# A change to a kernel

A Trainium2 kernel in raw Bass. Each change is traced through the code before it is run; then its result is given, and at the end why.

## The inputs

From the reference program:

~~~python
D_MODEL = 1024
BATCH = 1
SEQ = 128
DEPTH = 2
DEC_BATCH = 1
DEC_SEQ = 256
PAST_LEN = 128
GRID_W = 64
CHUNK = 128
EPS = 1e-6
A_GROUPS = 8
A_GROUP_DIM = 64
A_WIDTH = A_GROUPS * A_GROUP_DIM
B_HEADS = 8
B_QK_DIM = 64
B_V_DIM = 2 * B_QK_DIM
B_QK_WIDTH = B_HEADS * 2 * B_QK_DIM
B_WIDTH = B_HEADS * B_V_DIM
ROPE_THETA = 10000.0
ROPE_AXIS_DIM = B_QK_DIM // 2
ROPE_FREQS = ROPE_AXIS_DIM // 2
C_GROUPS = 4
C_GROUP_DIM = 128
C_WIDTH = C_GROUPS * C_GROUP_DIM
N_BRANCHES = 3
SPLIT_SIZES = (A_WIDTH, A_WIDTH, B_QK_WIDTH, B_QK_WIDTH, B_WIDTH, C_WIDTH, N_BRANCHES * D_MODEL)
IN_COLS = A_WIDTH * 2 + B_QK_WIDTH * 2 + B_WIDTH + C_WIDTH + N_BRANCHES * D_MODEL
N_EXPERTS = 16
N_EXPERT_GROUPS = 4
EXPERTS_PER_GROUP = N_EXPERTS // N_EXPERT_GROUPS
TOP_K = 2
D_EXPERT = 512
kernel_name = "hybrid_flow_prefix_diffattn_gmlp_fnet_moe"
_drawn_inputs = setup_inputs
def setup_inputs(seed: int = 0) -> dict:
    key = jax.random.key(seed)
    ks = iter(jax.random.split(key, 40))
    f32 = jnp.float32
    def nrm(shape, scale=1.0):
        return jax.random.normal(next(ks), shape, f32) * scale
    D = D_MODEL
    return {
        'x_prompt': nrm((BATCH, SEQ, D)),
        'x_sample': nrm((DEC_BATCH, DEC_SEQ, D)),
        'cache_k': nrm((DEC_BATCH, DEPTH, PAST_LEN, B_HEADS, 2 * B_QK_DIM)),
        'cache_v': nrm((DEC_BATCH, DEPTH, PAST_LEN, B_HEADS, B_V_DIM)),
        'c': nrm((DEC_BATCH, D)),
        'c_ctx': nrm((D,)),
        'w_mod': nrm((DEPTH, D, 6 * D), 0.1 * D ** -0.5),
        'b_mod': nrm((DEPTH, 6 * D), 0.02),
        'norm1_w': 1.0 + nrm((DEPTH, D), 0.02),
        'norm2_w': 1.0 + nrm((DEPTH, D), 0.02),
        'w_in': nrm((DEPTH, D, IN_COLS), D ** -0.5),
        'a_norm_w': 1.0 + nrm((DEPTH, A_WIDTH), 0.02),
        'a_w_s': nrm((DEPTH, A_GROUPS, CHUNK, CHUNK), CHUNK ** -0.5),
        'a_b_s': 1.0 + nrm((DEPTH, A_GROUPS, CHUNK), 0.1),
        'q_norm_w': 1.0 + nrm((DEPTH, B_QK_DIM), 0.02),
        'k_norm_w': 1.0 + nrm((DEPTH, B_QK_DIM), 0.02),
        'lambda_qk': nrm((DEPTH, 4, B_QK_DIM), 0.1),
        'subln_w': 1.0 + nrm((DEPTH, B_V_DIM), 0.02),
        'w_br_a': nrm((DEPTH, A_WIDTH, D), A_WIDTH ** -0.5),
        'w_br_b': nrm((DEPTH, B_WIDTH, D), B_WIDTH ** -0.5),
        'w_br_c': nrm((DEPTH, C_WIDTH, D), C_WIDTH ** -0.5),
        'w_out': nrm((DEPTH, D, D), D ** -0.5),
        'router_w': nrm((D, N_EXPERTS), D ** -0.5),
        'router_b': nrm((N_EXPERTS,), 0.01),
        'w_e_gate': nrm((DEPTH, N_EXPERTS, D, D_EXPERT), D ** -0.5),
        'w_e_up': nrm((DEPTH, N_EXPERTS, D, D_EXPERT), D ** -0.5),
        'w_e_down': nrm((DEPTH, N_EXPERTS, D_EXPERT, D), D_EXPERT ** -0.5),
    }
def setup_inputs(seed=0):
    import zlib
    import numpy as np
    out = dict(_drawn_inputs(seed))
    spreads = {}
    factors = {'cache_k': 3.346,
     'cache_v': 2.938,
     'norm1_w': 2.834,
     'norm2_w': 8.0,
     'a_norm_w': 8.0,
     'a_b_s': 8.0,
     'q_norm_w': 8.0,
     'k_norm_w': 2.8,
     'lambda_qk': 8.0,
     'subln_w': 8.0,
     'router_b': 6.254}
    for name, (base, spread) in spreads.items():
        noise = np.random.default_rng([zlib.crc32(name.encode()), seed]).standard_normal(out[name].shape)
        drawn = base * np.exp(spread * noise) if base else spread * noise
        out[name] = __import__('jax').numpy.asarray(drawn.astype(out[name].dtype))
    for name, factor in factors.items():
        out[name] = (out[name] * factor).astype(out[name].dtype)
    return out
~~~

## The kernel

This version passes the check below. Parts that the changes do not touch are left out, as marked.

~~~python
import math
import concourse.bass as bass
from concourse import mybir
F32 = mybir.dt.float32
F32R = mybir.dt.float32r
I32 = mybir.dt.int32
ACT = mybir.ActivationFunctionType
ALU = mybir.AluOpType
AX = mybir.AxisListType
P = 128
DEPTH = 2
D = 1024
NT = 3
T = NT * P
KD = D // P
W = 512
# ... lines 17 to 19 left out
DQ = 64
EPS = 1e-6
NE = 16
# ... lines 23 to 28 stand in the diff
W_IN_ORDER = [0, 1, 8, 2, 3, 4, 5, 6, 7]
BRANCHES = [("a", 0, 4), ("c", 2, 4), ("b", 1, 8)]
PAIRS_W_IN = 4 * len(W_IN_ORDER)
PAIRS_BR = sum(2 * (4 + s // 2) for _, _, s in BRANCHES)
PAIRS_OUT = 8
PAIRS_DENSE = PAIRS_W_IN + PAIRS_BR + PAIRS_OUT
# ... lines 35 to 43 stand in the diff
        USES.append(("gate", _g, _h, 4))
        USES.append(("br", _name, _h, _s // 2))
USES += [("out", 0, h, 4) for h in range(2)]
# ... lines 47 to 57 left out
R_NORM2 = R_MERGED + KD
R_BACK = R_NORM2 + KD
R_LOGITS = R_BACK + 4 * NT
# ... lines 61 to 67 stand in the diff
    acc_ready=len(USES), evac_act=N_IN + 6, evac_dve=8,
    v_sumsq=1, v_meansq=1, v_root=1, vn_done=1, ya_tok=1, ya_hi=4, ya_ready=4,
    yc_hi=4, yc_ready=4, dft_copied=4,
    qk_sumsq=6, qk_meansq=1, qk_root=1, qk_normed=1, rope_ready=1,
    lam_exp=1, lam_dot=1, lam_ready=1,
    qkT_acc=HEADS, qT_done=HEADS, kT_done=HEADS, score_acc=2 * HEADS, score_max=3 * HEADS,
    exp_done=3 * HEADS, diff_done=3 * HEADS, aT_acc=2 * HEADS, aT_copied=2 * HEADS,
# ... lines 75 to 86 stand in the diff
OVER_STEPS = dict(pe=14, act=10, dve=18, dma=16 * 6)
SLOT_BASE = 0
def build(nc, io):
    sems = {}
    def sem(name):
        if name not in sems:
            sems[name] = nc.alloc_semaphore(name)
        return sems[name]
    def at(name, l, k):
        return l * PER[name] + CREDIT.get(name, 0) + k
    top = [(nc.sbuf_base + 63) // 64 * 64]
    def place(name, shape, dt, offset=None):
        size = 4 * math.prod(shape[1:])
        if offset is None:
            offset = top[0]
            top[0] += (size + 31) // 32 * 32
        return nc.alloc_sbuf_tensor_at(name, shape, dt, offset=offset)
    def room(size):
        offset = top[0]
        top[0] += size
# ... lines 107 to 116 stand in the diff
    uv = place("uv", [P, NT, 2 * W], F32, r_uv)
    merged = place("merged", [P, NT, D], F32, r_uv)
    xn = place("xn", [P, NT, D], F32, r_uv)
    qk = place("qk", [P, HEADS, 2, NT, P], F32, r_qk)
    ybT = place("ybT", [P, HEADS, 2, T], F32R, r_qk)
# ... lines 122 to 147 left out
    eaT = place("eaT", [P, 2, 4, P], F32R, r_uv + 8192)
    h2 = place("h2", [P, 2, NT, D], F32R, r_qk)
    y = place("y", [P, NT, D], F32, r_vv)
    pick = place("pick", [P, NT, P], F32R, r_f)
    pickT = place("pickT", [P, 2, NT, P], F32R, r_f + 1536)
    oe = place("oe", [P, 2, D], F32R, r_ya)
    sg = place("sg", [P, W], F32, r_kc)
    ae = place("ae", [P, W], F32, r_kc + 2048)
# ... lines 156 to 158 left out
    iota = place("iota", [P, P], F32)
# ... lines 160 to 186 left out
    slot = place("slot", [P, NT, NE], F32)
    mask = place("mask", [P, NT, NE], F32)
    gate = place("gate", [P, NT, NE], F32)
# ... lines 190 to 192 left out
    ps = nc.alloc_psum_tensor("ps", [P, 8, W], F32)
# ... lines 194 to 197 left out
    w_eg = io["w_e_gate"].rearrange("l e k n -> (l e k) n")
    w_eu = io["w_e_up"].rearrange("l e k n -> (l e k) n")
    w_ed = io["w_e_down"].rearrange("l e k n -> (l e k) n")
    class Chain:
        def __init__(self, eng, name):
            self.eng, self.sem, self.n = eng, nc.alloc_semaphore(name), 0
        def link(self, ins):
            self.n += 1
            ins.then_inc(self.sem, 1)
            self.eng.wait_ge(self.sem, self.n)
    def over_at(eng, e, b, k):
        return e * (2 * OVER_STEPS[eng]) + ((b - 1) * OVER_STEPS[eng] + k)
    def second_pass(eng, l, turn):
        eng.wait_ge(sem("flag_ready"), at("flag_ready", l, 1))
        over = eng.value_load(flag[0:1, 0:1], min_val=0, max_val=1)
        with eng.If(over > 0):
            with eng.Fori(0, NE) as e:
                for b in (1, 2):
# ... lines 216 to 236 stand in the diff
        for t in range(NT):
            src = io["x_prompt"][0, :, :] if t == 0 else io["x_sample"][0, (t - 1) * P:t * P, :]
            sp.dma_start(x[:, t, :], src).then_inc(sem("x_in"), 16)
        for l in range(DEPTH):
# ... lines 241 to 245 left out
            for kind, which, half, pairs in USES:
                for k in range(pairs // 2):
                    if kind == "in":
                        load(l, c, w_in, l * D + k * W, which * W)
                    elif kind == "gate":
                        load(l, c, w_in, l * D + k * W, IN_COLS - 3 * D + which * D + half * W)
                    elif kind == "br":
                        load(l, c, w_br[which], l * pairs * 2 * P + k * W, half * W)
                    else:
# ... lines 255 to 267 stand in the diff
                    src = (w_eg, w_eg, w_eu, w_eu, w_ed, w_ed)[i]
                    row = (l * NE + e) * (D if i < 4 else W) + (i % 2 * W if i < 4 else 0)
                    col = 0 if i < 4 else (i % 2) * W
                    sp.dma_start(raw[:, 0, :, :], src[bass.ds(row, 4 * P), col:col + W].rearrange("(k p) n -> p k n", p=P)
                                 ).then_inc(sem(f"over_dma{l}"), 16)
            second_pass(sp, l, turn)
        sp.wait_ge(sem("x_ready"), at("x_ready", DEPTH - 1, 1))
        for t in range(NT):
            dst = io["y_prompt"][0, :, :] if t == 0 else io["y_sample"][0, (t - 1) * P:t * P, :]
            sp.dma_start(dst, x[:, t, :]).then_inc(sem("y_out"), 16)
        sp.wait_ge(sem("y_out"), 16 * NT)
    def tensor_program(pe):
        T3 = ((0, 0), (0, 1), (1, 0))
        def mm3(out, act_hl, w_hl, start, stop):
            for n, (i, j) in enumerate(T3):
                ins = pe.matmul(out, act_hl[i], w_hl[j], start=start and n == 0, stop=stop and n == 2)
            return ins
# ... lines 285 to 294 stand in the diff
        pe.wait_ge(sem("const_in"), 16 * N_CONST)
        transpose(ps[:, 0, 0:16], crow[:, :]).then_inc(sem("crow_acc"), 1)
        pe.sem_inc(sem("pair_used"), CREDIT["pair_used"])
        pe.wait_ge(sem("cs_ready"), 2)
        for l in range(DEPTH):
            for n in range(MOD_BLOCKS):
                if n >= 2:
                    pe.wait_ge(sem("modrow_done"), at("modrow_done", l, n - 1))
                elif l > 0:
                    pe.wait_ge(sem("comb_done"), at("comb_done", l - 1, 6 * NE))
                for q in range(4):
# ... lines 306 to 312 left out
                    last.then_inc(sem("pair_used"), 1)
# ... lines 314 to 359 left out
                            pe.wait_ge(sem("evac_dve"), at("evac_dve", l, prev + 1 - act_done(prev + 1)))
# ... lines 361 to 394 left out
                            pe.sem_inc(sem("pair_used"), 1)
                        else:
                            last.then_inc(sem("pair_used"), 1)
# ... lines 398 to 521 left out
            for t in range(NT):
                for half in range(2):
                    for s, src in enumerate((hTh, hTl)):
                        out = aux_start(r)
                        if r == R_BACK:
                            pe.wait_ge(sem("hT_ready"), at("hT_ready", l, 2 * KD))
# ... lines 528 to 543 left out
                    pe.matmul(out[:, t * NE:(t + 1) * NE], tri[:, 0 if s == t else 1, :], mask[:, s, :],
                              start=s == 0, stop=s == t)
            for s in range(NT):
# ... lines 547 to 622 stand in the diff
                def wait_dve(k):
                    pe.wait_ge(over_dve, over_at("dve", e, b, k))
                def chunk(i):
                    wait_dve(OVER_DVE[f"c{i}"])
                    for k in range(4):
                        s = (xeT if i < 4 else eaT)
# ... lines 629 to 633 left out
                wait_dve(OVER_DVE["pick"])
# ... lines 635 to 651 left out
                for c in range(6):
                    wait_dve(OVER_DVE["out_lo"] if c < 2 else OVER_DVE["part"] + c - 2)
# ... lines 654 to 658 left out
    def scalar_program(act):
        chain = Chain(act, "act_chain")
        link = chain.link
        def hi(l, p):
            c = p // 2
            act.wait_ge(landed[c % RAW], chunk_at(l, c))
            act.wait_ge(sem("pair_used"), at("pair_used", l, p - RING + 1))
            s = 2 * (p % 2)
            act.activation(wh[:, p % RING, :, :], raw[:, c % RAW, s:s + 2, :], ACT.Copy
                           ).then_inc(sem("hi_done"), 1)
# ... lines 669 to 671 left out
        for dst, src in const_loads():
            act.dma_start(dst, src).then_inc(sem("const_in"), 16)
        act.wait_ge(sem("const_in"), 16 * N_CONST)
        act.wait_ge(sem("crow_acc"), 1)
        act.activation(csil[:, :], ps[:, 0, 0:16], ACT.Silu).then_inc(sem("csil_done"), 1)
        act.wait_ge(sem("csil_done"), 1)
        for g in range(2):
            act.activation(cs[:, :, g], csil[:, 8 - 8 * g:16 - 8 * g], ACT.Copy).then_inc(sem("cs_hi"), 1)
        act.activation(rwh[:, :, :], rw[:, :, :], ACT.Copy).then_inc(sem("cs_hi"), 1)
        for l in range(DEPTH):
            act.wait_ge(sem("x_ready"), at("x_ready", l, 0))
# ... lines 683 to 744 left out
            done = [PAIRS_MOD + 3]
# ... lines 746 to 749 left out
            def evac(u):
                kind, which, half, _ = USES[u]
# ... lines 752 to 754 left out
                src = ps[:, base:base + NT, :]
# ... lines 756 to 849 left out
            for h in range(HEADS):
                act.wait_ge(sem("qkT_acc"), at("qkT_acc", l, h + 1))
                act.activation(qT[:, :], ps[:, 6, 0:T], ACT.Copy).then_inc(sem("qT_done"), 1)
                beside(1)
                for i, t in enumerate((1, 0, 2)):
                    act.wait_ge(sem("score_max"), at("score_max", l, 3 * h + max(i, 1) + 1))
                    for m in range(MAPS):
                        if t == 0:
                            out, src = e0[:, m, :], ps[:, 4 + m, T:4 * P]
                        else:
                            out, src = e12[:, t - 1, m, :], ps[:, (4 if t == 1 else 6) + m, 0:T]
# ... lines 861 to 896 left out
            for k in range(4, KD):
                split_hi(mT[:, 0, k, :], R_MERGED + k, "mT_hi", k)
            while done[0] < end + PAIRS_OUT:
                hi(l, done[0])
                done[0] += 1
            assert done[0] == PAIRS_MOD + PAIRS_DENSE
            act.wait_ge(sem("x_mid"), at("x_mid", l, 1))
            norm_stats(1)
            norm_hi(1)
            for i in range(3):
                hi(l, done[0])
                done[0] += 1
            for i in range(2 * NT):
                r = R_BACK + 2 * i
                act.wait_ge(sem("aux_ready"), at("aux_ready", l, r + 1))
                act.activation(h2[:, 0, i // 2, (i % 2) * W:(i % 2 + 1) * W], ps[:, 6 + r % 2, :], ACT.Copy
                               ).then_inc(sem("h2h_done"), 1)
# ... lines 914 to 948 stand in the diff
                    act.wait_ge(sem(f"over_pe{l}"), over_at("pe", e, b, k))
                def chunk(i):
                    act.wait_ge(sem(f"over_dma{l}"), over_at("dma", e, b, 16 * (i + 1)))
                    wait_pe(OVER_PE["gathered"] if i == 0 else OVER_PE[f"c{i - 1}"])
                    act.activation(wh[:, 0:2, :, :].rearrange("p r i n -> p (r i) n"), raw[:, 0, :, :], ACT.Copy
                                   ).then_inc(over_act, 1)
                wait_pe(OVER_PE["gathered"])
# ... lines 956 to 960 left out
                act.activation(sg[:, :], ps[:, 2, :], ACT.Silu).then_inc(over_act, 1)
# ... lines 962 to 971 left out
    def gpsimd_program(pool):
        for l in range(DEPTH):
            for p in range(PAIRS_MOD, PAIRS_MOD + PAIRS_DENSE):
                s = 2 * (p % 2)
                pool.wait_ge(sem("hi_done"), at("hi_done", l, p + 1))
                pool.tensor_tensor(wl[:, p % RING, :, :], raw[:, p // 2 % RAW, s:s + 2, :],
# ... lines 978 to 987 stand in the diff
            dve.wait_ge(sem("hi_done"), at("hi_done", l, p + 1))
            dve.tensor_tensor(wl[:, p % RING, :, :], raw[:, p // 2 % RAW, s:s + 2, :],
                              wh[:, p % RING, :, :].bitcast(F32), ALU.subtract).then_inc(sem("lo_dve"), 1)
# ... lines 991 to 997 left out
        for l in range(DEPTH):
# ... lines 999 to 1011 left out
            def norm_cols(which, r0):
                for k in range(KD + 1):
                    if k < KD:
                        r = r0 + k
                        dve.wait_ge(sem("aux_ready"), at("aux_ready", l, r + 1))
                        if k >= 2:
                            dve.wait_ge(sem("hT_ready"), at("hT_ready", l, which * KD + k - 1))
                        dve.tensor_scalar(full[:, k % 2, 0:P], aux(r)[:, 0:P], scl[:, which, k, 0:1],
                                          shf[:, which, k, 0:1], ALU.mult, ALU.add).then_inc(sem("aux_free0"), 1)
                        dve.tensor_scalar(full[:, k % 2, P:T], aux(r)[:, P:T], scl[:, which, k, 1:2],
                                          shf[:, which, k, 1:2], ALU.mult, ALU.add).then_inc(sem("full_done"), 1)
                        dve.wait_ge(sem("full_done"), at("full_done", l, which * KD + k + 1))
                        dve.sem_inc(sem("aux_free"), 1)
                    if k:
                        j = k - 1
                        dve.wait_ge(sem("hT_hi"), at("hT_hi", l, which * KD + j + 1))
                        dve.tensor_tensor(hTl[:, j, :], full[:, j % 2, :], hTh[:, j, :].bitcast(F32), ALU.subtract
                                          ).then_inc(sem("hT_ready"), 1)
            def split_lo(out, hi_part, r, name, n, ready):
# ... lines 1031 to 1034 left out
                dve.sem_inc(sem(ready), 1)
# ... lines 1036 to 1038 left out
            dve.tensor_reduce(lam[:, 0:2], lamv[:, 0:4:2, :], AX.X, ALU.add).then_inc(sem("lam_dot"), 1)
# ... lines 1040 to 1121 left out
            for s in range(2):
                for t in range(NT):
# ... lines 1124 to 1130 left out
                    else:
                        for j in range(2):
                            src = v.rearrange("p h (a j c) -> p h a j c", j=2, c=16)[:, :, :, 1 - j, :]
                            dst = tmp[:, :, :].rearrange("p h (a j c) -> p h a j c", j=2, c=16)[:, :, :, j, :]
# ... lines 1135 to 1145 left out
            def merge(n):
                u = FIRST_BR + 2 * n + 1
                base = 0 if u < FIRST_BR + 8 else 3 * (u % 2)
                half = n % 2
# ... lines 1150 to 1152 left out
                    dve.tensor_tensor(m, ps[:, base:base + NT, :], gs[:, :, :], ALU.mult).then_inc(sem("evac_dve"), 1)
                    dve.wait_ge(sem("evac_dve"), at("evac_dve", l, n + 1))
# ... lines 1155 to 1157 left out
                                      ).then_inc(sem("evac_dve"), 1)
                    dve.wait_ge(sem("evac_dve"), at("evac_dve", l, n + 1))
                    dve.tensor_tensor(m, m, gs[:, :, :], ALU.add).then_inc(sem("merged_done"), 1)
            dve.wait_ge(sem("lam_ready"), at("lam_ready", l, 1))
            for h in range(HEADS):
                dve.wait_ge(sem("qkT_acc"), at("qkT_acc", l, h + 1))
                dve.tensor_copy(kT[:, :], ps[:, 7, :]).then_inc(sem("kT_done"), 1)
                for i, t in enumerate((1, 0, 2)):
                    if t != 0:
                        dve.wait_ge(sem("score_acc"), at("score_acc", l, 2 * h + t))
                    if t == 0:
                        src = ps[:, 4:6, T:4 * P]
                    else:
                        b = 4 if t == 1 else 6
                        src = ps[:, b:b + 2, 0:T]
# ... lines 1173 to 1215 left out
            for half in range(2):
# ... lines 1217 to 1222 left out
                ins.then_inc(sem("evac_dve"), 1)
                dve.wait_ge(sem("evac_dve"), at("evac_dve", l, 7 + half))
# ... lines 1225 to 1231 left out
            for i in range(2 * NT):
# ... lines 1233 to 1235 left out
                dve.sem_inc(sem("aux_free"), 1)
# ... lines 1237 to 1240 left out
            dve.sem_inc(sem("h2_ready"), 1)
            dve.wait_ge(sem("score_done"), at("score_done", l, 1))
            dve.sem_inc(sem("aux_free"), 1)
# ... lines 1244 to 1265 left out
            dve.tensor_tensor(m48.rearrange("p (g i) -> p g i", i=EG), selv.rearrange("p (g i) -> p g i", i=EG),
                              grank.unsqueeze(2).to_broadcast([P, 12, EG]), ALU.mult).then_inc(sem("mask_done"), 1)
# ... lines 1268 to 1271 left out
            link(dve.tensor_tensor(gate[:, :, :], wgt.rearrange("p (t e) -> p t e", t=NT),
                                   den[:, 3:6].unsqueeze(2).to_broadcast([P, NT, NE]), ALU.mult))
            dve.wait_ge(sem("aux_ready"), at("aux_ready", l, R_SLOTS + 1))
            link(dve.scalar_tensor_tensor(slot[:, :, :].rearrange("p t e -> p (t e)"), aux(R_SLOTS)[:, 0:48], SLOT_BASE + 1.0, m48,
                                          ALU.add, ALU.mult))
            link(dve.tensor_scalar(slot[:, :, :], slot[:, :, :], -1.0, None, ALU.add))
            link(dve.tensor_reduce(cnt[:, 0:1], aux(R_SLOTS)[:, 48:64], AX.X, ALU.max))
# ... lines 1279 to 1340 stand in the diff
            def turn(e, b):
                over_dve = sem(f"over_dve{l}")
                def wait_act(k):
# ... lines 1344 to 1351 left out
                dve.tensor_scalar(cnt[:, 2:5], slot[:, :, bass.ds(e, 1)].rearrange("p t a -> p (t a)"),
                                  float(-P * b), None, ALU.add).then_inc(sem(f"over_col{l}"), 1)
# ... lines 1354 to 1359 left out
                wait_act(OVER_ACT["x_hi"])
                dve.tensor_tensor(xeT[:, 1, :, :], ps[:, 0:2, :].rearrange("p b (k n) -> p (b k) n", k=4),
                                  xeT[:, 0, :, :].bitcast(F32), ALU.subtract).then_inc(over_dve, 1)
# ... lines 1363 to 1368 left out
                dve.tensor_tensor(ae[:, :], ps[:, 3, :], sg[:, :], ALU.mult).then_inc(over_dve, 1)
                wait_act(OVER_ACT["a_hi"])
                dve.tensor_tensor(eaT[:, 1, :, :], ps[:, 7, :].rearrange("p (k n) -> p k n", k=4),
                                  eaT[:, 0, :, :].bitcast(F32), ALU.subtract).then_inc(over_dve, 1)
                chunk(4)
                chunk(5)
                wait_act(OVER_ACT["out_hi"])
# ... lines 1376 to 1378 left out
                for c in range(6):
                    t, half = c // 2, c % 2
                    dst = y[:, t, half * W:(half + 1) * W]
# ... lines 1382 to 1389 left out
            dve.tensor_tensor(x[:, :, :], x[:, :, :], y[:, :, :], ALU.add).then_inc(sem("x_ready"), 1)
# ... lines 1391 to 1446 left out
def kernel(**inputs):
# ... lines 1448 to 1455 left out
    for name, a in arrays.items():
        io[name] = nc.dram_tensor(name, a.shape, F32, kind="ExternalInput").ap()
    for name, shape in _OUTS:
        io[name] = nc.dram_tensor(name, shape, F32, kind="ExternalOutput").ap()
# ... lines 1460 to 1462 left out
~~~

## The check

Each version is built for the chip and then run in the instruction-level simulator with its race detector on. The run must end, and the outputs must be finite and agree with the reference within bounds. A version can fail by a data race, a semaphore race, a deadlock, NaN or inf, wrong values, a read of memory that it has not written, or a refusal by the build. The simulator fills memory that was never written with NaN and refuses most reads of bytes that still belong to an earlier tile.

## Change 1, to the kernel above

~~~diff
--- before.py
+++ after.py
@@ -23,6 +23,7 @@
 EG = 4
 RAW = 3
 RING = 3
+RING_MOE = 6
 LAM_INIT = [0.8 - 0.6 * math.exp(-0.3 * l) for l in range(DEPTH)]
 MOD_BLOCKS = 12
 PAIRS_MOD = 4 * MOD_BLOCKS
@@ -35,9 +36,12 @@
 PAIRS_EXPERT = 12
 PAIRS_MOE = PAIRS_EXPERT * NE
 PAIRS = PAIRS_MOD + PAIRS_DENSE + PAIRS_MOE
-PAIRS_DVE = PAIRS_MOD + PAIRS_MOE
+POOL_Q = (2, 5, 8)
+PAIRS_POOL = PAIRS_DENSE + len(POOL_Q) * NE
+PAIRS_DVE = PAIRS - PAIRS_POOL
 CHUNKS = PAIRS // 2
-assert PAIRS % RING == 0 and CHUNKS % RAW == 0 and PAIRS_EXPERT % RING == 0
+assert PAIRS % RING == 0 and CHUNKS % RAW == 0 and PAIRS_EXPERT % RING_MOE == 0
+assert (PAIRS_MOD + PAIRS_DENSE) % RING_MOE == 0 and (PAIRS_EXPERT // 2) % RAW == 0
 USES = [("in", b, 0, 4) for b in W_IN_ORDER]
 for _name, _g, _s in BRANCHES:
     for _h in range(2):
@@ -61,7 +65,7 @@
 R_SLOTS = R_LOGITS + 1
 AUX_ROUNDS = R_SLOTS + 1
 PER = dict(
-    pair_used=PAIRS, hi_done=PAIRS, lo_dve=PAIRS_DVE, lo_pool=PAIRS_DENSE,
+    pair_used=PAIRS, hi_done=PAIRS, lo_dve=PAIRS_DVE, lo_pool=PAIRS_POOL,
     mod_acc=MOD_BLOCKS, modrow_done=MOD_BLOCKS, mcol_acc=1, col_ready=1, gate_acc=8, gate_done=8,
     sumsq=2, meansq=2, root=2, xn_done=2, full_done=2 * KD, hT_hi=2 * KD, hT_ready=2 * KD,
     aux_ready=AUX_ROUNDS, aux_free=AUX_ROUNDS,
@@ -75,12 +79,12 @@
     o_acc=HEADS, o_copied=HEADS, o_sumsq=1, o_meansq=1, o_root=1, o_normed=1,
     yb_hi=HEADS, yb_ready=HEADS, merged_done=6, mT_hi=KD, mT_ready=KD, x_mid=1,
     h2h_done=2 * NT, h2_ready=1, score_done=1, mask_done=1, slot_done=1, flag_ready=1,
-    P_ready=NE, X_acc=NE, PT_acc=NE, PT_done=NE, xe_hi=NE, xe_ready=NE, gate_e=NE, up_e=NE, silu_done=NE,
-    a_done=NE, eT_acc=NE, eT_hi=NE, eT_ready=NE, down_e=NE, out_hi=NE, out_ready=NE,
+    pick_ready=NE, X_acc=NE, PT_acc=NE, PT_done=NE, xe_hi=NE, xe_ready=NE, silu_done=NE,
+    a_done=NE, eT_acc=NE, eT_hi=NE, eT_ready=NE, out_hi=NE, out_ready=NE,
     comb_acc=6 * NE, comb_done=6 * NE, y_zero=1, x_ready=1,
     small_in=16 * 9, cache_in=16 * 2, kv_out=16 * 2, dft_in=16 * 3,
 )
-CREDIT = dict(pair_used=RING, lo_dve=2 * RAW, x_ready=1)
+CREDIT = dict(pair_used=RING, x_ready=1)
 OVER_PE = dict(gathered=1, c0=2, c1=3, c2=4, c3=5, turned=6, c4=7, c5=8, part=9)
 OVER_ACT = dict(x_hi=1, c0=2, c1=3, c2=4, c3=5, silu=6, a_hi=7, c4=8, c5=9, out_hi=10)
 OVER_DVE = dict(pick=1, x_lo=2, pickT=3, c0=4, c1=5, c2=6, c3=7, a=8, a_lo=9, c4=10, c5=11, out_lo=12, part=13)
@@ -107,10 +111,15 @@
         return offset
     x = place("x", [P, NT, D], F32)
     raw = place("raw", [P, RAW, 4, W], F32)
+    wh_at = top[0]
     wh = place("wh", [P, RING, 2, W], F32R)
+    hTh = place("hTh", [P, KD, T], F32R)
+    wl_at = top[0]
     wl = place("wl", [P, RING, 2, W], F32R)
-    hTh = place("hTh", [P, KD, T], F32R)
     hTl = place("hTl", [P, KD, T], F32R)
+    assert 4 * KD * T == 4 * (RING_MOE - RING) * 2 * W
+    wxh = place("wxh", [P, RING_MOE, 2, W], F32R, wh_at)
+    wxl = place("wxl", [P, RING_MOE, 2, W], F32R, wl_at)
     gbc = place("gbc", [P, 2, 2, D], F32)
     r_uv, r_qk, r_vv, r_f = room(12288), room(24576), room(12288), room(6144)
     r_ya, r_yc, r_kc, r_z = room(12288), room(12288), room(8192), room(14336)
@@ -216,21 +225,42 @@
                     turn(e, b)
             eng.wait_ge(sem(f"over_dve{l}"), 2 * NE * OVER_STEPS["dve"])
         eng.end_ifs()
+    def expert_loop(eng, expert):
+        expert(0, 0, first=True)
+        for e in range(1, NE - 1, 2):
+            expert(e, 1)
+            expert(e + 1, 0)
+        expert(NE - 1, (NE - 1) % 2, last_one=True)
     landed = [sem(f"chunk_landed{i}") for i in range(RAW)]
     def chunk_at(l, c):
         return 16 * (l * (CHUNKS // RAW) + c // RAW + 1)
+    CHUNKS_EXPERT = PAIRS_EXPERT // 2
+    def pairs_by(l, e, q, pairs_kept):
+        kept = [i for i in range(PAIRS_EXPERT) if pairs_kept(i)]
+        return len(kept) * (e + q // PAIRS_EXPERT) + sum(1 for i in kept if i <= q % PAIRS_EXPERT)
+    def used_at(l, e, q):
+        return at("pair_used", l, PAIRS_MOD + PAIRS_DENSE + q + 1) + e * PAIRS_EXPERT
+    def lo_at(l, e, q):
+        pool = q % PAIRS_EXPERT in POOL_Q
+        n = pairs_by(l, e, q, lambda i: (i in POOL_Q) == pool)
+        return ("lo_pool", at("lo_pool", l, PAIRS_DENSE) + n) if pool else ("lo_dve", at("lo_dve", l, PAIRS_MOD) + n)
+    def expert_chunk_at(l, e, j):
+        return 16 * (l * (CHUNKS // RAW) + (PAIRS_MOD + PAIRS_DENSE) // 2 // RAW + j // RAW + 1) + e * (16 * (CHUNKS_EXPERT // RAW))
     def sync_program(sp):
+        def split(l, e, j):
+            for q in (2 * j, 2 * j + 1):
+                name, value = lo_at(l, e, q)
+                if q % 2 or q % PAIRS_EXPERT in POOL_Q or (q + 1) % PAIRS_EXPERT in POOL_Q:
+                    sp.wait_ge(sem(name), value)
         def load(l, c, src, row, col):
-            if not isinstance(c, int) or c >= RAW:
-                p = 2 * (c - RAW) + 2
-                if p <= PAIRS_MOD:
-                    sp.wait_ge(sem("lo_dve"), at("lo_dve", l, p))
-                elif p <= PAIRS_MOD + PAIRS_DENSE:
-                    sp.wait_ge(sem("lo_pool"), at("lo_pool", l, p - PAIRS_MOD))
-                else:
-                    sp.wait_ge(sem("lo_dve"), at("lo_dve", l, p - PAIRS_DENSE))
+            p = 2 * (c - RAW) + 2
+            if c < RAW:
+                if l > 0:
+                    split(l - 1, NE - 1, CHUNKS_EXPERT + c - RAW)
+            elif p <= PAIRS_MOD:
+                sp.wait_ge(sem("lo_dve"), at("lo_dve", l, p))
             else:
-                sp.wait_ge(sem("lo_dve"), at("lo_dve", l, 2 * (c - RAW) + 2))
+                sp.wait_ge(sem("lo_pool"), at("lo_pool", l, p - PAIRS_MOD))
             sp.dma_start(raw[:, c % RAW, :, :],
                          src[bass.ds(row, 4 * P), col:col + W].rearrange("(k p) n -> p k n", p=P)
                          ).then_inc(landed[c % RAW], 16)
@@ -255,13 +285,18 @@
                         load(l, c, w_out, l * D + k * W, half * W)
                     c += 1
             for e in range(NE):
-                for src in (w_eg, w_eu):
-                    for k in range(2):
-                        load(l, c, src, (l * NE + e) * D + k * W, 0)
-                        c += 1
-                for k in range(2):
-                    load(l, c, w_ed, (l * NE + e) * W, k * W)
-                    c += 1
+                for j in range(CHUNKS_EXPERT):
+                    if e == 0 and j < RAW:
+                        sp.wait_ge(sem("lo_pool"), at("lo_pool", l, PAIRS_DENSE + 2 * (j - RAW) + 2))
+                    else:
+                        split(l, e, j - RAW)
+                    if j < 4:
+                        src, row, col = (w_eg, w_eu)[j // 2], (l * NE + e) * D + j % 2 * W, 0
+                    else:
+                        src, row, col = w_ed, (l * NE + e) * W, (j - 4) * W
+                    sp.dma_start(raw[:, j % RAW, :, :],
+                                 src[bass.ds(row, 4 * P), col:col + W].rearrange("(k p) n -> p k n", p=P)
+                                 ).then_inc(landed[j % RAW], 16)
             def turn(e, b):
                 for i in range(6):
                     sp.wait_ge(sem(f"over_dve{l}"), over_at("dve", e, b, OVER_DVE["pick"] if i == 0 else OVER_DVE[f"c{i - 1}"]))
@@ -285,10 +320,8 @@
         def wait_pair(l, p):
             if p < PAIRS_MOD:
                 pe.wait_ge(sem("lo_dve"), at("lo_dve", l, p + 1))
-            elif p < PAIRS_MOD + PAIRS_DENSE:
+            else:
                 pe.wait_ge(sem("lo_pool"), at("lo_pool", l, p - PAIRS_MOD + 1))
-            else:
-                pe.wait_ge(sem("lo_dve"), at("lo_dve", l, p - PAIRS_DENSE + 1))
         def transpose(out, in_, **kw):
             n = in_.shape[0]
             return pe.transpose(out, in_, ident[0:n, 0:n])
@@ -547,76 +580,76 @@
                 last = pe.matmul(out[:, NT * NE:(NT + 1) * NE], tri[:, 1, :], mask[:, s, :],
                                  start=s == 0, stop=s == NT - 1)
             last.then_inc(sem("aux_ready"), 1)
-            def gather(e):
-                pe.wait_ge(sem("P_ready"), at("P_ready", l, e + 1))
-                if e == 0:
-                    pe.wait_ge(sem("h2_ready"), at("h2_ready", l, 1))
-                    pe.wait_ge(sem("evac_dve"), at("evac_dve", l, 8))
-                    pe.wait_ge(sem("slot_done"), at("slot_done", l, 1))
-                for k in range(KD):
-                    o = ps[:, k // 4, (k % 4) * P:(k % 4 + 1) * P]
+            def gather(e, half):
+                if half == 0:
+                    pe.wait_ge(sem("pick_ready"), at("pick_ready", l, 1) + e)
+                for k in range(4 * half, 4 * half + 4):
+                    o = ps[:, half, (k % 4) * P:(k % 4 + 1) * P]
                     for s in range(2):
                         for t in range(NT):
                             last = pe.matmul(o, h2[:, s, t, k * P:(k + 1) * P], pick[:, t, :],
                                              start=s == 0 and t == 0, stop=s == 1 and t == NT - 1)
-                last.then_inc(sem("X_acc"), 1)
-                if e >= 1:
-                    pe.wait_ge(sem("comb_done"), at("comb_done", l, 6 * (e - 1) + 0) if e == 1 else at("comb_done", l, 6 * (e - 1)))
+                if half:
+                    last.then_inc(sem("X_acc"), 1)
+            def turn_pick():
                 for t in range(NT):
                     last = transpose(ps[:, 6, t * P:(t + 1) * P], pick[:, t, :].bitcast(F32))
                 last.then_inc(sem("PT_acc"), 1)
-            def combine(e, c):
+            def combine(e, odd, c):
                 t, half = c // 2, c % 2
-                if c == 0:
-                    pe.wait_ge(sem("out_ready"), at("out_ready", l, e + 1))
-                    pe.wait_ge(sem("PT_done"), at("PT_done", l, min(e + 2, NE)))
-                elif c >= 2:
-                    pe.wait_ge(sem("comb_done"), at("comb_done", l, 6 * e + c - 1))
+                if c >= 2:
+                    pe.wait_ge(sem("comb_done"), at("comb_done", l, c - 1) + e * 6)
                 for s in range(2):
-                    last = pe.matmul(ps[:, 6 + c % 2, :], pickT[:, e % 2, t, :],
+                    last = pe.matmul(ps[:, 6 + c % 2, :], pickT[:, odd, t, :],
                                      oe[:, s, half * W:(half + 1) * W], start=s == 0, stop=s == 1)
                 last.then_inc(sem("comb_acc"), 1)
-            gather(0)
-            for e in range(NE):
-                p0 = PAIRS_MOD + PAIRS_DENSE + PAIRS_EXPERT * e
-                pe.wait_ge(sem("xe_ready"), at("xe_ready", l, e + 1))
+            def expert(e, odd, first=False, last_one=False):
+                pe.wait_ge(sem("xe_ready"), at("xe_ready", l, 1) + e)
                 for q in range(8):
-                    p = p0 + q
-                    wait_pair(l, p)
+                    name, value = lo_at(l, e, q)
+                    pe.wait_ge(sem(name), value)
                     for i in range(2):
                         k = 2 * (q % 4) + i
                         last = mm3(ps[:, 2 + q // 4, :], (xeT[:, 0, k, :], xeT[:, 1, k, :]),
-                                   (wh[:, p % RING, i, :], wl[:, p % RING, i, :]), start=k == 0, stop=k == KD - 1)
+                                   (wxh[:, q % RING_MOE, i, :], wxl[:, q % RING_MOE, i, :]), start=k == 0, stop=k == KD - 1)
                     last.then_inc(sem("pair_used"), 1)
-                    if e and q >= 2:
-                        combine(e - 1, q - 2)
-                    if q == 3:
-                        pe.wait_ge(sem("pair_used"), at("pair_used", l, p + 1))
-                        pe.sem_inc(sem("gate_e"), 1)
-                    if q == 7:
-                        pe.wait_ge(sem("pair_used"), at("pair_used", l, p + 1))
-                        pe.sem_inc(sem("up_e"), 1)
-                if e < NE - 1:
-                    gather(e + 1)
-                pe.wait_ge(sem("a_done"), at("a_done", l, e + 1))
-                if e:
-                    pe.wait_ge(sem("comb_done"), at("comb_done", l, 6 * e))
+                    if q >= 2 and not first:
+                        if q == 2:
+                            pe.wait_ge(sem("out_ready"), at("out_ready", l, 0) + e)
+                            pe.wait_ge(sem("PT_done"), at("PT_done", l, 1) + e)
+                        combine(e - 1, 1 - odd, q - 2)
+                if not last_one:
+                    gather(e + 1, 0)
+                pe.wait_ge(sem("a_done"), at("a_done", l, 1) + e)
+                if not first:
+                    pe.wait_ge(sem("comb_done"), at("comb_done", l, 0) + e * 6)
                 for k in range(4):
                     last = transpose(ps[:, 7, k * P:(k + 1) * P], ae[:, k * P:(k + 1) * P])
                 last.then_inc(sem("eT_acc"), 1)
-                pe.wait_ge(sem("eT_ready"), at("eT_ready", l, e + 1))
-                for q in range(4):
-                    p = p0 + 8 + q
-                    wait_pair(l, p)
+                if not last_one:
+                    gather(e + 1, 1)
+                    if first:
+                        pe.wait_ge(sem("PT_done"), at("PT_done", l, 1))
+                    turn_pick()
+                pe.wait_ge(sem("eT_ready"), at("eT_ready", l, 1) + e)
+                for q in range(8, PAIRS_EXPERT):
+                    name, value = lo_at(l, e, q)
+                    pe.wait_ge(sem(name), value)
                     for i in range(2):
                         k = 2 * (q % 2) + i
-                        last = mm3(ps[:, 4 + q // 2, :], (eaT[:, 0, k, :], eaT[:, 1, k, :]),
-                                   (wh[:, p % RING, i, :], wl[:, p % RING, i, :]), start=k == 0, stop=k == 3)
+                        last = mm3(ps[:, 4 + (q - 8) // 2, :], (eaT[:, 0, k, :], eaT[:, 1, k, :]),
+                                   (wxh[:, q % RING_MOE, i, :], wxl[:, q % RING_MOE, i, :]), start=k == 0, stop=k == 3)
                     last.then_inc(sem("pair_used"), 1)
-                pe.wait_ge(sem("pair_used"), at("pair_used", l, p + 1))
-                pe.sem_inc(sem("down_e"), 1)
+            pe.wait_ge(sem("h2_ready"), at("h2_ready", l, 1))
+            pe.wait_ge(sem("evac_dve"), at("evac_dve", l, 8))
+            pe.wait_ge(sem("slot_done"), at("slot_done", l, 1))
+            gather(0, 0)
+            gather(0, 1)
+            turn_pick()
+            expert_loop(pe, expert)
+            pe.wait_ge(sem("out_ready"), at("out_ready", l, NE))
             for c in range(6):
-                combine(NE - 1, c)
+                combine(NE - 1, (NE - 1) % 2, c)
             def turn(e, b):
                 over_dve = sem(f"over_dve{l}")
                 over_pe = sem(f"over_pe{l}")
@@ -914,35 +947,41 @@
             act.wait_ge(sem("aux_ready"), at("aux_ready", l, R_LOGITS + 1))
             act.activation(s_r[:, :, :].rearrange("p t e -> p (t e)"), ps[:, 6 + R_LOGITS % 2, 0:NT * NE], ACT.Sigmoid
                            ).then_inc(sem("score_done"), 1)
-            def x_hi(e):
-                act.wait_ge(sem("X_acc"), at("X_acc", l, e + 1))
+            def expert_hi(e, q):
+                j = q // 2
+                act.wait_ge(landed[j % RAW], expert_chunk_at(l, e, j))
+                if not (isinstance(e, int) and 12 * e + q < RING_MOE):
+                    act.wait_ge(sem("pair_used"), used_at(l, e, q - RING_MOE))
+                s = 2 * (q % 2)
+                act.activation(wxh[:, q % RING_MOE, :, :], raw[:, j % RAW, s:s + 2, :], ACT.Copy
+                               ).then_inc(sem("hi_done"), 1)
+            def gathered(e, odd):
+                act.wait_ge(sem("X_acc"), at("X_acc", l, 1) + e)
                 act.activation(xeT[:, 0, :, :], ps[:, 0:2, :].rearrange("p b (k n) -> p (b k) n", k=4), ACT.Copy
                                ).then_inc(sem("xe_hi"), 1)
-            def out_hi(e):
-                act.wait_ge(sem("down_e"), at("down_e", l, e + 1))
+                act.wait_ge(sem("PT_acc"), at("PT_acc", l, 1) + e)
+                act.activation(pickT[:, odd, :, :], ps[:, 6, 0:T].rearrange("p (t n) -> p t n", t=NT), ACT.Copy
+                               ).then_inc(sem("PT_done"), 1)
+            def expert(e, odd, first=False, last_one=False):
+                for q in range(4, 9):
+                    expert_hi(e, q)
+                act.wait_ge(sem("pair_used"), used_at(l, e, 3))
+                act.activation(sg[:, :], ps[:, 2, :], ACT.Silu).then_inc(sem("silu_done"), 1)
+                for q in range(9, 12 if last_one else 13):
+                    expert_hi(e, q)
+                act.wait_ge(sem("eT_acc"), at("eT_acc", l, 1) + e)
+                act.activation(eaT[:, 0, :, :], ps[:, 7, :].rearrange("p (k n) -> p k n", k=4), ACT.Copy
+                               ).then_inc(sem("eT_hi"), 1)
+                if not last_one:
+                    gathered(e + 1, 1 - odd)
+                    for q in range(13, 16):
+                        expert_hi(e, q)
+                act.wait_ge(sem("pair_used"), used_at(l, e, PAIRS_EXPERT - 1))
                 act.activation(oe[:, 0, :].rearrange("p (b n) -> p b n", b=2), ps[:, 4:6, :], ACT.Copy
                                ).then_inc(sem("out_hi"), 1)
-            x_hi(0)
-            for e in range(NE):
-                p0 = PAIRS_MOD + PAIRS_DENSE + PAIRS_EXPERT * e
-                if e:
-                    out_hi(e - 1)
-                for q in range(3, 8):
-                    hi(l, p0 + q)
-                act.wait_ge(sem("gate_e"), at("gate_e", l, e + 1))
-                act.activation(sg[:, :], ps[:, 2, :], ACT.Silu).then_inc(sem("silu_done"), 1)
-                for q in range(8, 11):
-                    hi(l, p0 + q)
-                if e < NE - 1:
-                    x_hi(e + 1)
-                act.wait_ge(sem("eT_acc"), at("eT_acc", l, e + 1))
-                act.activation(eaT[:, 0, :, :], ps[:, 7, :].rearrange("p (k n) -> p k n", k=4), ACT.Copy
-                               ).then_inc(sem("eT_hi"), 1)
-                hi(l, p0 + 11)
-                if e < NE - 1:
-                    for q in range(3):
-                        hi(l, p0 + PAIRS_EXPERT + q)
-            out_hi(NE - 1)
+            expert_hi(0, 3)
+            gathered(0, 0)
+            expert_loop(act, expert)
             def turn(e, b):
                 over_act = sem(f"over_act{l}")
                 def wait_pe(k):
@@ -978,10 +1017,24 @@
                                    wh[:, p % RING, :, :].bitcast(F32), ALU.subtract).then_inc(sem("lo_pool"), 1)
             pool.wait_ge(sem("h2_ready"), at("h2_ready", l, 1))
             pool.memset(y[:, :, :], 0.0).then_inc(sem("y_zero"), 1)
+            def make_pick(e):
+                for t in range(NT):
+                    ins = pool.tensor_scalar(pick[:, t, :], iota[:, :], slot[:, t, bass.ds(e, 1)], None, ALU.is_equal)
+                ins.then_inc(sem("pick_ready"), 1)
+            def expert(e, odd, first=False, last_one=False):
+                if not last_one:
+                    pool.wait_ge(sem("PT_acc"), at("PT_acc", l, 1) + e)
+                    make_pick(e + 1)
+                for q in POOL_Q:
+                    pool.wait_ge(sem("hi_done"), at("hi_done", l, PAIRS_MOD + PAIRS_DENSE + q + 1) + e * PAIRS_EXPERT)
+                    pool.tensor_tensor(wxl[:, q % RING_MOE, :, :], raw[:, q // 2 % RAW, 2 * (q % 2):2 * (q % 2) + 2, :],
+                                       wxh[:, q % RING_MOE, :, :].bitcast(F32), ALU.subtract).then_inc(sem("lo_pool"), 1)
+            pool.wait_ge(sem("slot_done"), at("slot_done", l, 1))
+            make_pick(0)
+            expert_loop(pool, expert)
     def vector_program(dve):
         chain = Chain(dve, "dve_chain")
         link = chain.link
-        dve.sem_inc(sem("lo_dve"), CREDIT["lo_dve"])
         dve.sem_inc(sem("x_ready"), 1)
         def lo(l, p):
             s = 2 * (p % 2)
@@ -1279,62 +1332,53 @@
             dve.tensor_scalar(flag[:, 0:1], cnt[:, 0:1], float(P - SLOT_BASE), None, ALU.is_gt).then_inc(sem("flag_ready"), 1)
             dve.sem_inc(sem("aux_free"), 1)
             dve.sem_inc(sem("slot_done"), 1)
-            def make_pick(e, b):
-                for t in range(NT):
-                    ins = dve.tensor_scalar(pick[:, t, :], iota[:, :], slot[:, t, e:e + 1], None, ALU.is_equal)
-                ins.then_inc(sem("P_ready"), 1)
+            def expert_lo(e, q):
+                if q % PAIRS_EXPERT in POOL_Q:
+                    return
+                dve.wait_ge(sem("hi_done"), at("hi_done", l, PAIRS_MOD + PAIRS_DENSE + q + 1) + e * PAIRS_EXPERT)
+                dve.tensor_tensor(wxl[:, q % RING_MOE, :, :], raw[:, q // 2 % RAW, 2 * (q % 2):2 * (q % 2) + 2, :],
+                                  wxh[:, q % RING_MOE, :, :].bitcast(F32), ALU.subtract).then_inc(sem("lo_dve"), 1)
             def gathered(e):
-                dve.wait_ge(sem("xe_hi"), at("xe_hi", l, e + 1))
+                dve.wait_ge(sem("xe_hi"), at("xe_hi", l, 1) + e)
                 dve.tensor_tensor(xeT[:, 1, :, :], ps[:, 0:2, :].rearrange("p b (k n) -> p (b k) n", k=4),
                                   xeT[:, 0, :, :].bitcast(F32), ALU.subtract).then_inc(sem("xe_ready"), 1)
-                dve.wait_ge(sem("PT_acc"), at("PT_acc", l, e + 1))
-                dve.tensor_copy(pickT[:, e % 2, :, :], ps[:, 6, 0:T].rearrange("p (t n) -> p t n", t=NT)
-                                ).then_inc(sem("PT_done"), 1)
             def out_lo(e):
-                dve.wait_ge(sem("out_hi"), at("out_hi", l, e + 1))
+                dve.wait_ge(sem("out_hi"), at("out_hi", l, 1) + e)
                 dve.tensor_tensor(oe[:, 1, :].rearrange("p (b n) -> p b n", b=2), ps[:, 4:6, :],
                                   oe[:, 0, :].bitcast(F32).rearrange("p (b n) -> p b n", b=2), ALU.subtract
                                   ).then_inc(sem("out_ready"), 1)
             def combine(e, c):
                 t, half = c // 2, c % 2
                 dst = y[:, t, half * W:(half + 1) * W]
-                dve.wait_ge(sem("comb_acc"), at("comb_acc", l, 6 * e + c + 1))
-                dve.scalar_tensor_tensor(dst, ps[:, 6 + c % 2, :], gate[:, t, e:e + 1], dst, ALU.mult, ALU.add
+                dve.wait_ge(sem("comb_acc"), at("comb_acc", l, c + 1) + e * 6)
+                dve.scalar_tensor_tensor(dst, ps[:, 6 + c % 2, :], gate[:, t, bass.ds(e, 1)], dst, ALU.mult, ALU.add
                                          ).then_inc(sem("comb_done"), 1)
-            dve.wait_ge(sem("flag_ready"), at("flag_ready", l, 1))
-            make_pick(0, 0)
-            p0 = PAIRS_MOD + PAIRS_DENSE
-            lo(l, p0)
-            lo(l, p0 + 1)
+            def expert(e, odd, first=False, last_one=False):
+                expert_lo(e, 3)
+                expert_lo(e, 4)
+                for c in range(6):
+                    if c < 5:
+                        expert_lo(e, 5 + c)
+                    if not first:
+                        combine(e - 1, c)
+                dve.wait_ge(sem("silu_done"), at("silu_done", l, 1) + e)
+                dve.wait_ge(sem("pair_used"), used_at(l, e, 7))
+                dve.tensor_tensor(ae[:, :], ps[:, 3, :], sg[:, :], ALU.mult).then_inc(sem("a_done"), 1)
+                expert_lo(e, 10)
+                dve.wait_ge(sem("eT_hi"), at("eT_hi", l, 1) + e)
+                dve.tensor_tensor(eaT[:, 1, :, :], ps[:, 7, :].rearrange("p (k n) -> p k n", k=4),
+                                  eaT[:, 0, :, :].bitcast(F32), ALU.subtract).then_inc(sem("eT_ready"), 1)
+                expert_lo(e, 11)
+                if not last_one:
+                    gathered(e + 1)
+                    for q in range(12, 15):
+                        expert_lo(e, q)
+                out_lo(e)
+            for q in range(3):
+                expert_lo(0, q)
             gathered(0)
             dve.wait_ge(sem("y_zero"), at("y_zero", l, 1))
-            for e in range(NE):
-                p0 = PAIRS_MOD + PAIRS_DENSE + PAIRS_EXPERT * e
-                if e < NE - 1:
-                    dve.wait_ge(sem("PT_acc"), at("PT_acc", l, e + 1))
-                    make_pick(e + 1, 0)
-                if e:
-                    out_lo(e - 1)
-                for q in range(2, 8):
-                    lo(l, p0 + q)
-                    if e:
-                        combine(e - 1, q - 2)
-                dve.wait_ge(sem("silu_done"), at("silu_done", l, e + 1))
-                dve.wait_ge(sem("up_e"), at("up_e", l, e + 1))
-                dve.tensor_tensor(ae[:, :], ps[:, 3, :], sg[:, :], ALU.mult).then_inc(sem("a_done"), 1)
-                for q in range(8, 10):
-                    lo(l, p0 + q)
-                if e < NE - 1:
-                    gathered(e + 1)
-                dve.wait_ge(sem("eT_hi"), at("eT_hi", l, e + 1))
-                dve.tensor_tensor(eaT[:, 1, :, :], ps[:, 7, :].rearrange("p (k n) -> p k n", k=4),
-                                  eaT[:, 0, :, :].bitcast(F32), ALU.subtract).then_inc(sem("eT_ready"), 1)
-                lo(l, p0 + 10)
-                lo(l, p0 + 11)
-                if e < NE - 1:
-                    lo(l, p0 + 12)
-                    lo(l, p0 + 13)
-            out_lo(NE - 1)
+            expert_loop(dve, expert)
             for c in range(6):
                 combine(NE - 1, c)
             dve.wait_ge(sem("comb_done"), at("comb_done", l, 6 * NE))
~~~

### Trace

1. Diff in order.
 - Constants: `RING_MOE = 6`; `POOL_Q = (2, 5, 8)`; `PAIRS_POOL` and `PAIRS_DVE` re-counted, with new asserts.
 - PER and CREDIT: `pick_ready` replaces `P_ready`; `gate_e`, `up_e`, `down_e` go; the `lo_dve` credit goes.
 - SBUF: order becomes wh, hTh, wl, hTl, with `wxh` and `wxl` laid over the pairs.
 - Helpers: `expert_loop`, `used_at`, `lo_at`, `expert_chunk_at`.
 - sync: `split`, a new `load`, new expert loads.
 - tensor: gather in halves, `turn_pick`, a reordered expert body, banks 0 to 7.
 - scalar: `expert_hi`; it also copies pickT.
 - gpsimd: `make_pick` and three subtractions per expert.
 - vector: the remaining subtractions, ae, eaT, oe, combine.

2. Constants. PAIRS_W_IN = 36, PAIRS_BR = 12 + 12 + 16 = 40, out 8, so dense is 84. With 48 mod pairs the experts start at pair 132; 132 % 6 = 0. PAIRS = 324 and CHUNKS = 162. PAIRS_POOL = 84 + 48 = 132, PAIRS_DVE = 192 = 48 + 144. The asserts hold.

3. Overlay. wh is 3·2·512·4 = 12288 bytes and hTh is 8·384·4 = 12288, adjacent; wxh is 24576. Slots 0 to 2 are wh, slots 3 to 5 are hTh; wl and hTl match. Total space does not change. The three early `hi` calls write pairs 132, 133, 134 into wh slots 0, 1, 2, which are wxh slots of q 0, 1, 2: same bytes.

4. Can `expert_hi(0, 3)` overwrite hTh while the router still reads it? It skips pair_used for 12e+q < 6. Scalar has already waited `aux_ready` at R_LOGITS + 1, set by the last logits matmul. The Trainium skill's TensorE page says MATMULs complete in program order, so earlier hTh and hTl reads are done; R_SLOTS reads tri and mask. DVE's hTh reads fed hT_ready, which precedes those matmuls. Pool's q = 5 write to hTl bytes waits hi_done of q 5, after that same point. DVE's q = 3 follows its R_SLOTS wait. Closed.

5. Return to layer 1. Scalar's last act in the expert loop waits `used_at(l, 15, 11)`, so slots 3 to 5 are read out before hTh is rewritten, and layer 1 begins with an x_ready wait. hTl is rewritten by DVE after its comb_done waits. Closed.

6. Counts. hi: 3 + 1, then 12 calls for each of 15 experts and 8 for the last: 192. DVE: q 0, 1, then seven per expert (3, 4, 6, 7, 9, 10, 11) and two ahead for 15 experts: 2 + 112 + 30 = 144. Pool 3·16 = 48. Every engine's q order is monotone. `expert_loop` visits 0, (1,2) to (13,14), 15, and odd equals e % 2 throughout.

7. Raw loads. e=0, j=0 waits lo_pool 84 - 6 + 2 = 80, i.e. dense pairs 78, 79 subtracted, chunk 63, slot 0. e=0, j=4 waits q 2 (Pool) and q 3 (DVE). j=5 waits q 4 (DVE) and 5 (Pool). e=7, j=0 calls split with j = -3: q -6 is skipped, q -5 maps to 7: 9·6 + 6 = 60 past the base, covering both DVE pairs. j=1 maps to q 8 and 9. Layer 1, c=0 waits q 7 of expert 15: 48 + 135 + 6 = 189; c=1 waits Pool q 8 and DVE q 9; c=2 waits q 11. `expert_chunk_at` gives 16(54l + 22 + j//3 + 1) + 32e, matching two loads per slot per expert. The removed credit of 6 goes together with its sem_inc, and mod waits remain bare counts. The mod loop's loads are left out; the printed `load` works for integer c.

8. Ring reuse. `used_at` includes the credit of 3 that tensor really increments. q=6 waits q 0; q=12 (slot 0) waits q 6; q=15 (slot 3) waits q 9; e=7, q=4 waits pair -2, which is q 10 of expert 6, slot 4. pair_used comes after TensorE consumed the low half, so wxl is safe through hi_done. Old `hi(1, 0)` requires 322 layer-0 pairs done; slot 0's last use is pair 318. Closed.

9. Pick. Pool writes pick(e+1) only after PT_acc(e), and the transposes follow both gather halves on TensorE, so no read remains. Its first pick waits slot_done, which DVE increments after the linked (waited) slot writes. PE waits pick_ready e+1 before gather(e, 0). Pool touches only SBUF here: iota, slot, pick, raw, wxh, wxl. The Trainium skill warns that consecutive Pool instructions do not synchronise the cores; none of the new ones reads another's output, and each core finishes its three pick tiles in order before the semaphore. Closed.

10. PSUM banks.
 - Banks 0, 1: gather(e+1) follows xe_ready(e), after scalar and DVE reads.
 - Banks 2, 3: next expert follows a_done(e), DVE's product after the silu.
 - Banks 4, 5: q 8 of e+1 follows the out_ready wait at q 2.
 - Bank 6: turn_pick(e+1) follows comb_done 6e, or PT_done 1 for the first; combine c=0 follows PT_done e+1.
 - Bank 7: transposes follow comb_done 6e; combine c=1 follows eT_ready.
 Final combine: banks 6 and 7 are free by comb_done 90 and eT_ready 16. Before expert 0, slot_done also covers the logits and slots banks.

11. SBUF operands. pickT[1-odd] is written after PT_acc(e+1), behind combine(e-1, 1-odd) on TensorE. oe high is rewritten after used 11, behind combine(e-1). sg: scalar's expert e+1 silu waits q 3 of e+1, which TensorE reached after a_done(e). ae and eaT are likewise behind TensorE's program order. xeT(e+1) follows X_acc(e+1), after q 7 of e. Closed.

12. Is there a cycle? Middle expert: DVE lo 6 needs hi 6, which needs used q 0. DVE lo 9 stands after combine 3, needing TensorE's q 5 and its Pool low; Pool's wait PT_acc(e) was met in expert e-1. hi 9 stands after silu, needing q 3 only. hi 12 needs chunk (e+1, 0), which needs DVE lo 7, before the loop ends. The eT transposes need a_done, then combine 5, issued after q 7. Gather halves and turn_pick(e+1) need pick(e+1), made at the start of Pool's expert e. hi 13 to 15 need q 7, 8, 9, whose lows 8 and 9 and eT_ready do not need them. DVE out_lo needs out_hi, which needs q 11, whose low precedes it. Chunk (e+1, 1) needs Pool q 8 and DVE q 9. Last trip drops the look-ahead on every engine. No cycle.

13. Second pass. DVE's first pick comes after comb_done 96, behind all Pool and scalar writes to pick and pickT; sync's raw slot 0 waits that pick. The split arithmetic is unchanged, merely moved between engines.

14. Weighing. No step leaves an unordered access or a wrong count. The riskiest new access is scalar's write of wxh slots 3 to 5 over hTh without a pair_used wait; `act.wait_ge(sem("aux_ready"), at("aux_ready", l, R_LOGITS + 1))` closes it. The remaining doubt lies in left-out tensors and mod-loop lines. The forecast is that this version passes.

Verdict before the run: it passes the check (chance of passing: 86 in 100).

### Result

The version read memory that it had not written, or went out of bounds.

~~~text
RuntimeError: Attempt to read data for sbuf tensor wxh_55 (id: 12) accessed memory that's potentially conflicting with
  - wh_51 (line 107, 
~~~

## Why change 1 failed

Another version passed the same check. Against the failing version:

~~~diff
--- before.py
+++ after.py
@@ -936,9 +936,18 @@
             act.wait_ge(sem("x_mid"), at("x_mid", l, 1))
             norm_stats(1)
             norm_hi(1)
-            for i in range(3):
-                hi(l, done[0])
-                done[0] += 1
+            def expert_hi(e, q):
+                j = q // 2
+                act.wait_ge(landed[j % RAW], expert_chunk_at(l, e, j))
+                if isinstance(e, int) and e == 0 and q < RING:
+                    act.wait_ge(sem("pair_used"), used_at(l, e, q - RING))
+                elif not (isinstance(e, int) and e == 0 and q < RING_MOE):
+                    act.wait_ge(sem("pair_used"), used_at(l, e, q - RING_MOE))
+                s = 2 * (q % 2)
+                act.activation(wxh[:, q % RING_MOE, :, :], raw[:, j % RAW, s:s + 2, :], ACT.Copy
+                               ).then_inc(sem("hi_done"), 1)
+            for q in range(RING):
+                expert_hi(0, q)
             for i in range(2 * NT):
                 r = R_BACK + 2 * i
                 act.wait_ge(sem("aux_ready"), at("aux_ready", l, r + 1))
@@ -947,14 +956,6 @@
             act.wait_ge(sem("aux_ready"), at("aux_ready", l, R_LOGITS + 1))
             act.activation(s_r[:, :, :].rearrange("p t e -> p (t e)"), ps[:, 6 + R_LOGITS % 2, 0:NT * NE], ACT.Sigmoid
                            ).then_inc(sem("score_done"), 1)
-            def expert_hi(e, q):
-                j = q // 2
-                act.wait_ge(landed[j % RAW], expert_chunk_at(l, e, j))
-                if not (isinstance(e, int) and 12 * e + q < RING_MOE):
-                    act.wait_ge(sem("pair_used"), used_at(l, e, q - RING_MOE))
-                s = 2 * (q % 2)
-                act.activation(wxh[:, q % RING_MOE, :, :], raw[:, j % RAW, s:s + 2, :], ACT.Copy
-                               ).then_inc(sem("hi_done"), 1)
             def gathered(e, odd):
                 act.wait_ge(sem("X_acc"), at("X_acc", l, 1) + e)
                 act.activation(xeT[:, 0, :, :], ps[:, 0:2, :].rearrange("p b (k n) -> p (b k) n", k=4), ACT.Copy
~~~

The overlay gives the bytes of `wh` a second name: `wxh = place("wxh", [P, RING_MOE, 2, W], F32R, wh_at)`. Before the expert phase, scalar still prepares expert 0's first three pairs with `hi(l, done[0])`. Its pairs are 132, 133 and 134, written through `wh[:, p % RING, :, :]` into slots 0, 1 and 2.

The changed readers use the other name. `expert_lo(0, q)` on VectorE reads `wxh[:, q % RING_MOE, :, :]`, and the expert matmuls read it as well. Nothing has written `wxh` slots 0 to 2, so the simulator finds the bytes belonging to `wh` and refuses. The first refused read is likely `expert_lo(0, 0)`; the message names only the two tensors.

The repair replaces the three `hi` calls with `for q in range(RING): expert_hi(0, q)`, which writes `wxh`. The waits keep their values. For q = 0 both forms wait for `pair_used` of pair 129, and chunk 66 gives 16(54l + 23) either way.

Address, data and order are therefore unchanged, and the repair satisfies the ownership rule by writing under the name `wxh`; that rule comes from the check's text and the message. By the code, a chip would read the intended values from this access; that was not run.

The trace in hindsight. Step 3 went wrong. It reached the exact place, "The three early `hi` calls write pairs 132, 133, 134 into wh slots 0, 1, 2, which are wxh slots of q 0, 1, 2: same bytes", and closed on equal addresses. It assumed that a write under `wh` counts as a write of `wxh`.

The check says that most reads of bytes still belonging to an earlier tile are refused. Three printed lines showed the mismatch: `hi` writes `wh[:, p % RING, :, :]`, `expert_lo` reads `wxh[:, q % RING_MOE, :, :].bitcast(F32)`, and scalar's own expert work starts only at `expert_hi(0, 3)`. Step 6 even counted "hi: 3 + 1", so three of the 192 writes were known to go through the old name.

Step 14 then ranked slots 3 to 5 as riskiest. Those slots are written under `wxh` before they are read; slots 0 to 2 were the ones without such a write. The pair-count, raw-load and ring-reuse numbers of steps 2, 7 and 8 hold on recount.

To carry over. When a change lays a new tensor name over a buffer that earlier code still fills, list for each slot the name of its last write and of its first read. In this simulator, equal bytes and correct waits do not make most reads under the other name legal.
